# A change to a kernel

A Trainium2 kernel in Tile. Each change is traced through the code before it is run; then its result is given, and at the end why.

## The inputs

From the reference program:

~~~python
D_MODEL = 2048
BATCH = 1
SEQ = 256
DEPTH = 1
DEC_BATCH = 8
DEC_SEQ = 1
PAST_LEN = 256
PAGE_SIZE = 128
W_A = 2048
N_A_GROUPS = 8
A_GROUP = W_A // N_A_GROUPS
CHUNK = 128
W_B = 2048
N_B_BLOCKS = 16
B_BLOCK = W_B // N_B_BLOCKS
CONV_W = 4
C_RG = 8.0
N_HEADS = 16
HEAD_DIM = 128
N_KV = 4
N_IDX_HEADS = 16
IDX_DIM = 64
TOPK_MAX = 256
QBLOCK = 128
N_BRANCH = 3
EPS = 1e-6
SPLIT_SIZES = (W_A, W_A, W_A, W_B, W_B, N_HEADS * HEAD_DIM, N_KV * HEAD_DIM, N_KV * HEAD_DIM, N_IDX_HEADS * IDX_DIM, IDX_DIM, N_IDX_HEADS, N_HEADS * HEAD_DIM, N_BRANCH * D_MODEL)
N_IN = sum(SPLIT_SIZES)
kernel_name = 'hybrid_gmlp_rglru_dsa_decode_step'
_drawn_inputs = setup_inputs
def setup_inputs(seed: int = 0) -> dict:
    kit = iter(jax.random.split(jax.random.key(seed), 40))
    f32 = jnp.float32
    def nrm(shape, s=1.0):
        return jax.random.normal(next(kit), shape, f32) * s
    n_pages = PAST_LEN // PAGE_SIZE
    n_phys = (DEC_BATCH * n_pages * 5) // 4
    a_c = jax.random.uniform(next(kit), (DEPTH, W_B), f32, 0.9, 0.999)
    p = a_c ** (1.0 / C_RG)
    perm = jax.random.permutation(next(kit), n_phys)
    return {
        'x_prompt': nrm((BATCH, SEQ, D_MODEL)),
        'x_sample': nrm((DEC_BATCH, DEC_SEQ, D_MODEL)),
        'c_prompt': nrm((BATCH, D_MODEL)),
        'c_sample': nrm((DEC_BATCH, D_MODEL)),
        'cache_k': nrm((DEPTH, n_phys, PAGE_SIZE, N_KV, HEAD_DIM)),
        'cache_v': nrm((DEPTH, n_phys, PAGE_SIZE, N_KV, HEAD_DIM)),
        'cache_kidx': nrm((DEPTH, n_phys, PAGE_SIZE, IDX_DIM)),
        'state_conv': nrm((DEPTH, DEC_BATCH, CONV_W - 1, W_B)),
        'state_h': nrm((DEPTH, DEC_BATCH, W_B), 0.5),
        'page_table': perm[:DEC_BATCH * n_pages].reshape(DEC_BATCH, n_pages).astype(jnp.int32),
        'w_mod': nrm((DEPTH, D_MODEL, 3 * D_MODEL), 0.5 * D_MODEL ** -0.5),
        'b_mod': nrm((DEPTH, 3 * D_MODEL), 0.01),
        'g_pre': 1.0 + nrm((DEPTH, D_MODEL), 0.02),
        'w_in': nrm((DEPTH, D_MODEL, N_IN), D_MODEL ** -0.5),
        'g_v': 1.0 + nrm((DEPTH, W_A), 0.02),
        'w_s': nrm((DEPTH, N_A_GROUPS, CHUNK, CHUNK), CHUNK ** -0.5),
        'b_s': nrm((DEPTH, N_A_GROUPS, CHUNK), 0.01),
        'w_conv': nrm((DEPTH, CONV_W, W_B), CONV_W ** -0.5),
        'b_conv': nrm((DEPTH, W_B), 0.01),
        'w_rg_a': nrm((DEPTH, N_B_BLOCKS, B_BLOCK, B_BLOCK), B_BLOCK ** -0.5),
        'b_rg_a': nrm((DEPTH, W_B), 0.01),
        'w_rg_x': nrm((DEPTH, N_B_BLOCKS, B_BLOCK, B_BLOCK), B_BLOCK ** -0.5),
        'b_rg_x': nrm((DEPTH, W_B), 0.01),
        'lam': jnp.log(p) - jnp.log1p(-p),
        'w_pa': nrm((DEPTH, W_A, D_MODEL), W_A ** -0.5),
        'w_pb': nrm((DEPTH, W_B, D_MODEL), W_B ** -0.5),
        'w_pc': nrm((DEPTH, N_HEADS * HEAD_DIM, D_MODEL), (N_HEADS * HEAD_DIM) ** -0.5),
        'w_out': nrm((DEPTH, D_MODEL, D_MODEL), D_MODEL ** -0.5),
        'g_post': 1.0 + nrm((DEPTH, D_MODEL), 0.02),
    }
def setup_inputs(seed=0):
    import zlib
    import numpy as np
    out = dict(_drawn_inputs(seed))
    spreads = {}
    factors = {'g_pre': 2.709,
     'g_v': 7.583,
     'b_s': 8.0,
     'b_rg_a': 37.181,
     'b_rg_x': 26.454,
     'g_post': 23.345,
     'b_conv': 3.097}
    for name, (base, spread) in spreads.items():
        noise = np.random.default_rng([zlib.crc32(name.encode()), seed]).standard_normal(out[name].shape)
        drawn = base * np.exp(spread * noise) if base else spread * noise
        out[name] = jnp.asarray(drawn.astype(out[name].dtype))
    for name, factor in factors.items():
        out[name] = (out[name] * factor).astype(out[name].dtype)
    return out
~~~

## The kernel

This version passes the check below. Parts that the changes do not touch are left out, as marked.

~~~python
from collections import defaultdict
from contextlib import ExitStack
import concourse.bass as bass
import concourse.tile as tile
from concourse import mybir
from concourse._compat import with_exitstack
F32 = mybir.dt.float32
F32R = mybir.dt.float32r
I32 = mybir.dt.int32
AF = mybir.ActivationFunctionType
OP = mybir.AluOpType
PSUM = bass.MemoryType.PSUM
P = 128
D = 2048
KB = D // P
NP = 256
NS = 8
T = NP + NS
PAGES = 2
N_PHYS = 20
KEYS = 257
EPS = 1e-6
# ... lines 23 to 27 left out
U, VA, ZA, XB, ZB, Q, K, V, QI, KI, WI, ZC, GM = (
    0, 2048, 4096, 6144, 8192, 10240, 12288, 12800, 13312, 14336, 14400, 14416, 16464)
ORDER = [("ki", 0)]
ORDER += [("k", j) for j in range(4)] + [("v", j) for j in range(4)] + [("qi", j) for j in range(8)]
ORDER += [("va", j) for j in range(KB)] + [("q", j) for j in range(KB)] + [("zc", j) for j in range(KB)]
ORDER += [x for j in range(KB) for x in (("g2", j), ("pc", j))]
ORDER += [x for j in range(KB) for x in (("u", j), ("za", j))]
ORDER += [x for j in range(KB) for x in (("g0", j), ("pa", j))]
# ... lines 36 to 44 stand in the diff
    def __init__(self):
        self.at = defaultdict(list)
        self.now = 0
    def spawn(self, gen, delay=1):
        self.at[self.now + delay].append(gen)
    def run(self):
        for gen in self.at.pop(self.now, []):
            d = next(gen, None)
            if d is not None:
                self.at[self.now + d].append(gen)
        self.now += 1
    def drain(self):
        while self.at:
            self.run()
@with_exitstack
def trunk_kernel(ctx: ExitStack, tc: tile.TileContext, a: dict, o: dict):
    nc = tc.nc
    act, dve, pool, pe, sp = nc.scalar, nc.vector, nc.gpsimd, nc.tensor, nc.sync
    const = ctx.enter_context(tc.tile_pool(name="const", bufs=1))
    big = ctx.enter_context(tc.tile_pool(name="big", bufs=6))
    wpool = ctx.enter_context(tc.tile_pool(name="wpool", bufs=1))
# ... lines 66 to 69 left out
    def slot(name, dt=F32, shape=(P, KB, T)):
        return big.tile(list(shape), dt, name=name, tag="big")
    def w(name, n=T, bufs=12):
        return work.tile([P, n], F32, name=name, tag="w", bufs=bufs)
    def acc(name):
        return ps.tile([P, 512], F32, name=name, tag="acc", bufs=3)
    def pss(name):
        return ps.tile([P, 512], F32, name=name, tag="s", bufs=3)
    def pst(name):
        return ps.tile([P, 512], F32, name=name, tag="t", bufs=2)
    copy = lambda out, x, scale=1.0: act.activation(out, x, AF.Copy, scale=scale)
    mul = lambda out, x, y: dve.tensor_tensor(out, x, y, OP.mult)
    add = lambda out, x, y: dve.tensor_tensor(out, x, y, OP.add)
    sub = lambda out, x, y: dve.tensor_tensor(out, x, y, OP.subtract)
    stt = lambda out, x, s, y, p, q: dve.scalar_tensor_tensor(out, x, s, y, op0=p, op1=q)
    f32 = lambda x: x.bitcast(F32)
# ... lines 86 to 92 stand in the diff
    dve.memset(ones, 1.0)
    jp = const.tile([P, P], I32, name="jp")
    pool.iota(jp, pattern=[[1, P]], base=0, channel_multiplier=-1)
    ident = const.tile([P, P], F32, name="ident")
    dve.tensor_scalar(ident, jp, 0.0, None, op0=OP.is_equal)
    def prm(c, k, n=1):
        return par[:, c + k:c + k + n]
    mA = const.tile([P, KB, 9], F32, name="mA")
# ... lines 101 to 111 stand in the diff
    rowc = const.tile([P, 16], F32, name="rowc")
    st = par[:, C_SC:C_END].rearrange("p (k j b) -> p k j b", k=KB, j=3)
    h0 = par[:, C_SH:C_SC].rearrange("p (k b) -> p k b", k=KB)
    tch = w("tch")
    ctf = ct.rearrange("p k r -> p (k r)")
# ... lines 117 to 243 stand in the diff
    dve.tensor_copy(ptf, pti)
    pidx = ctile("pidx", [P, 2])
    pool.iota(pidx[:, 0:1], pattern=[[0, 1]], base=0, channel_multiplier=1, allow_small_or_imprecise_dtypes=True)
    pool.iota(pidx[0:64, 1:2], pattern=[[0, 1]], base=0, channel_multiplier=1, allow_small_or_imprecise_dtypes=True)
    pool.iota(pidx[64:P, 1:2], pattern=[[0, 1]], base=0, channel_multiplier=1, allow_small_or_imprecise_dtypes=True)
    rows = ctile("rows", [P, 5, 16], I32)
    rowf = ctile("rowf", [P, 16])
    dve.tensor_scalar(rowf, ptf, 128.0, pidx[:, 0:1], op0=OP.mult, op1=OP.add)
# ... lines 252 to 263 stand in the diff
    sel = ctile("sel", [NS, 4, 32])
    dve.memset(sel, 0.0)
    dve.tensor_scalar(sel[:, :, 0:8], sli.rearrange("p (c x) -> p c x", c=4), 0.0, None, op0=OP.is_equal)
    rep = ctile("rep", [16, NS, 16])
    dve.tensor_copy(rep, ident[0:16, None, 0:16].to_broadcast([16, NS, 16]))
    blk = ctile("blk", [P, NS])
    dve.memset(blk, 1.0)
    pool.affine_select(blk, blk, [[-16, NS]], OP.is_ge, 0.0, base=0, channel_multiplier=1)
    pool.affine_select(blk, blk, [[16, NS]], OP.is_ge, 0.0, base=15, channel_multiplier=-1)
    qipad = ctile("qipad", [P, 4, 64])
    pool.memset(qipad, 0.0)
    qpad = [ctile(f"qpad{i}", [P, 4, 64]) for i in range(2)]
# ... lines 276 to 281 stand in the diff
    vsb = ctile("vsb", [P, 512])
    wiT = ctile("wiT", [16, T])
    kiT = ctile("kiT", [P, T])
    wn = ctile("wn", [P, 2, 16])
    wsel = ctile("wsel", [P, NS])
    score = ctile("score", [P, 384])
# ... lines 288 to 302 stand in the diff
            pe.transpose(p[:, c * 16:c * 16 + 16], wiT[:, c * P:(c + 1) * P], ident[0:16, 0:16])
        pe.matmul(p[:, 32:32 + NS], rep.rearrange("p b h -> p (b h)"), wiT[:, NP:T], start=True, stop=True,
                  skip_group_check=True)
# ... lines 306 to 322 stand in the diff
            pe.transpose(p[:, c * P:(c + 1) * P], vt[:, c * P:(c + 1) * P], ident)
        pe.transpose(p[0:NS, 256:384], vt[:, NP:T], ident)
        dve.tensor_copy(vn[:, :, j * P:(j + 1) * P], p[:, 0:256].rearrange("p (c d) -> p c d", c=2))
        dve.tensor_copy(vs8[:, j * P:(j + 1) * P], p[0:NS, 256:384])
        if j == 3:
            yield 2
            p = pst("vsP")
            pe.matmul(p, sel.rearrange("b c r -> b (c r)"), vs8, start=True, stop=True)
            copy(vsb, p)
    def post_qi(j, src):
        qi = w("qi")
        copy(qi, src)
        qs = qi[:, NP:T].rearrange("p (c s) -> p c s", c=4)
        for e in range(2):
            for s in range(2):
                pool.tensor_copy(qipad[64 * e:64 * e + 64, :, 48 * s + 2 * j + e],
# ... lines 339 to 347 left out
        for e in range(2):
# ... lines 349 to 351 left out
            for c, (lo, hi) in enumerate(((0, P), (P, 384))):
                if hd == 0:
                    dve.tensor_scalar(score[:, lo:hi], r[:, lo:hi], wn[:, c, 0:1], None, op0=OP.mult)
                else:
                    stt(score[:, lo:hi], r[:, lo:hi], wn[:, c, hd:hd + 1], score[:, lo:hi], OP.mult, OP.add)
        if j == 7:
            tasks.spawn(top_k(), 1)
    def causal(x, fill):
        pool.affine_select(x[:, 0:P], x[:, 0:P], [[-1, P]], OP.is_ge, fill, base=0, channel_multiplier=1)
        pool.affine_select(x[:, P:384], x[:, P:384], [[-1, NP]], OP.is_ge, fill, base=P, channel_multiplier=1)
    def top_k():
        causal(score, FILL)
        p = pss("slP")
# ... lines 365 to 371 stand in the diff
        yield 1
        p = pst("ssP")
        pe.matmul(p[0:NS, 0:KEYS], wsel, sr[:, 0:KEYS], start=True, stop=True)
        copy(ss, p[0:NS, 0:KEYS])
        mx = [ctile(f"mx{i}", [P, 8]) for i in range(3)]
        for r in range(TOPK // 8):
# ... lines 378 to 392 stand in the diff
        pe.matmul(p[:, 0:KEYS], sel.rearrange("b c r -> b (c r)"), ss, start=True, stop=True)
        copy(biasr, p[:, 0:KEYS])
    def post_va(j, src):
        if j == 0:
            S["vA"] = slot("vA", shape=(P, 2, D))
# ... lines 398 to 400 left out
        act.activation(s, g, AF.Square)
        if j == 0:
            pool.tensor_copy(sqacc, s)
# ... lines 404 to 416 stand in the diff
                          skip_group_check=True)
            pe.matmul(p[:, 2:2 + NS], ones, sqacc[:, NP:T], start=True, stop=True, skip_group_check=True)
# ... lines 419 to 442 stand in the diff
        p = pss("sP")
        pe.matmul(p[:, 0:P], qt[:, 0:P], kT[:, n, 0:P], start=True, stop=True, skip_group_check=True)
        pe.matmul(p[:, P:384], qt[:, P:NP], kT[:, n, 0:NP], start=True, stop=True, skip_group_check=True)
# ... lines 446 to 458 stand in the diff
        pe.matmul(p[:, P:NP], vn[:, 1, n * P:(n + 1) * P], et[:, NP:384], start=False, stop=True,
                  skip_group_check=True)
        copy(S["oc"][:, h, 0:NP], p[:, 0:NP])
    def softmax(e, parts):
        m = ctile("sm", [P, 8], bufs=4)
        for i, (s, b, lo, hi) in enumerate(parts):
            dve.tensor_tensor_reduce(out=e[:, lo:hi], in0=s, in1=b, op0=OP.add, op1=OP.max, scale=1.0,
                                     scalar=FILL, accum_out=m[:, i:i + 1])
        k = len(parts)
        dve.tensor_scalar(m[:, 2:2 + k], m[:, 0:k], -SCALE, None, op0=OP.mult)
        for i, (s, b, lo, hi) in enumerate(parts):
            act.activation(e[:, lo:hi], e[:, lo:hi], AF.Exp, bias=m[:, 2 + i:3 + i], scale=SCALE,
                           accum_out=m[:, 4 + i:5 + i])
# ... lines 472 to 495 stand in the diff
        yield 1
        p = pst("spT")
        for i in range(2):
            pe.transpose(p[:, i * P:(i + 1) * P], e[:, i * P:(i + 1) * P], ident)
# ... lines 500 to 502 left out
        yield 1
        p = pst("soP")
        first = True
        for s in range(2):
            for g in range(PAGES):
                for c in range(4):
                    pe.matmul(p[32 * c:32 * c + 32, 0:P], ppad[n % 2][:, g, c, 32 * s:32 * s + 32],
# ... lines 510 to 515 stand in the diff
        p = pst("soT")
        pe.transpose(p[:, 0:P], so[:, 0:P], ident)
# ... lines 518 to 525 stand in the diff
        if scale == 1.0:
            sub(al[:, j, :], x, f32(ah[:, j, :]))
        else:
            stt(al[:, j, :], x, scale, f32(ah[:, j, :]), OP.mult, OP.subtract)
    def operands(j):
        if j == 0:
            S["ah"] = slot("ah", F32R)
            S["al"] = slot("al", F32R)
    def silu2(src):
        t = w("tz")
        act.activation(t, src, AF.Tanh, scale=0.5)
        d = w("dz")
        stt(d, t, 1.0, src, OP.add, OP.mult)
# ... lines 539 to 546 stand in the diff
        hi_lo(j, x)
    G = {}
    def post_g(j, src):
# ... lines 550 to 552 left out
        yield
    def post_pc(j, src):
        if j == 0:
            S["mg"] = slot("mg")
        stt(S["mg"][:, j, :], G.pop(j), 1.0, src, OP.add, OP.mult)
        return
        yield
# ... lines 560 to 604 left out
    def post_xb(j, src):
# ... lines 606 to 628 left out
        stt(ti, ti, 1.0, xc, OP.add, OP.mult)
        a2 = w("a2")
        pool.tensor_tensor(a2, aa, aa, OP.mult)
        stt(th, a2, 1.0, th, OP.add, OP.mult)
        yield 1
        act.activation(th, th, AF.Sqrt, scale=0.25)
        mul(ti, ti, th)
        h = w("h")
        dve.tensor_tensor_scan(h[:, 0:NP], aa[:, 0:NP], ti[:, 0:NP], 0.0, OP.mult, OP.add)
        mul(h[:, NP:T], aa[:, NP:T], h0[:, j, :])
        add(h[:, NP:T], h[:, NP:T], ti[:, NP:T])
        pool.tensor_copy(hout[:, j, :], h[:, NP - 1:T])
        yield 1
        x = w("hx")
# ... lines 643 to 650 stand in the diff
        yield
    def post_out(j, src):
        if j == 0:
# ... lines 654 to 665 stand in the diff
        yield
    POST = dict(ki=post_ki, k=post_k, v=post_v, qi=post_qi, va=post_va, q=post_q, zc=post_zc, g2=post_g, pc=post_pc,
                u=post_u, za=post_za, g0=post_g, pa=post_pa, xb=post_xb, zb=post_zb, g1=post_g1, pb=post_pb,
                out=post_out)
    def start_a():
        phase.close()
        ab = phase.enter_context(tc.tile_pool(name="branches", bufs=1))
        S["wsT"] = ab.tile([P, 8, P], F32, name="wsT")
        S["bsb"] = ab.tile([P, 8, P], F32, name="bsb")
        sp.dma_start(S["wsT"], a["wsT"])
        sp.dma_start(S["bsb"].rearrange("p g i -> p (g i)"),
                     bass.AP(tensor=a["bs"].tensor, offset=0, ap=[[0, P], [1, 1024]]))
        sp.dma_start(rowc, bass.AP(tensor=a["bs"].tensor, offset=1024, ap=[[0, P], [1, 16]]))
# ... lines 679 to 685 left out
    def log_sigmoid(ab, out, x):
# ... lines 687 to 690 left out
        dve.tensor_scalar(t[1], t[0], 2.0, None, op0=OP.add)
        dve.reciprocal(t[1], t[1])
        mul(t[0], t[0], t[1])
        mul(t[1], t[0], t[0])
        last = 19
        dve.tensor_scalar(t[2], t[1], 1.0 / last, 1.0 / (last - 2), op0=OP.mult, op1=OP.add)
        for d in range(last - 4, 0, -2):
            mul(t[2], t[2], t[1])
            dve.tensor_scalar(t[2], t[2], 1.0 / d, None, op0=OP.add)
        mul(t[2], t[2], t[0])
        dve.tensor_scalar(t[3], x, 0.0, 4.0, op0=OP.min, op1=OP.mult)
        stt(out, t[2], -8.0, t[3], OP.mult, OP.add)
    def start_b():
        S["wrg"] = slot("wrg", shape=(P, 2, KB, P))
        sp.dma_start(S["wrg"], a["wrg"])
# ... lines 706 to 720 stand in the diff
        early = j < EARLY
        if early or k0 == 0:
# ... lines 723 to 737 stand in the diff
                copy(pj, c[:, 0:T])
            elif not last:
                add(pj, c[:, 0:T], pj)
# ... lines 741 to 758 stand in the diff
    import numpy as np
# ... lines 760 to 779 stand in the diff
    c = np.concatenate([i["c_prompt"], i["c_sample"]], 0)
    par = np.concatenate([feat(v).reshape(P, -1) for v in (
        i["g_pre"][0], i["g_v"][0], i["g_post"][0], i["b_mod"][0].reshape(3, D), i["b_conv"][0], i["w_conv"][0],
        i["b_rg_a"][0], i["b_rg_x"][0], i["lam"][0])] + [
# ... lines 784 to 790 stand in the diff
        cv=i["cache_v"][0].transpose(2, 0, 1, 3).reshape(-1, P),
        cidx=i["cache_kidx"][0].transpose(0, 2, 1).reshape(-1, P),
        wsT=i["w_s"][0].transpose(2, 0, 1),
        bs=np.concatenate([i["b_s"][0].reshape(-1), i["w_s"][0, :, 0, 0], i["b_s"][0, :, 0]])[None],
        wrg=np.stack([i["w_rg_a"][0], i["w_rg_x"][0]]).transpose(2, 0, 1, 3))
    return {k: np.ascontiguousarray(v) for k, v in ins.items()}
OUTS = dict(y=(P, KB, T), k=(P, 4, T), v=(4, P, T), ki=(64, T), conv=(P, KB, 27), h=(P, KB, 9), gv=(P, KB, NS))
def _build(nc, ins):
    a = {n: nc.dram_tensor(f"in_{n}", v.shape, mybir.dt.from_np(v.dtype), kind="ExternalInput").ap()
         for n, v in ins.items()}
    o = {n: nc.dram_tensor(f"out_{n}", s, F32, kind="ExternalOutput").ap() for n, s in OUTS.items()}
    with tile.TileContext(nc) as tc:
        trunk_kernel(tc, a, o)
def _results(r):
    import numpy as np
    y, k, v, ki, conv, h, gv = (np.asarray(r[f"out_{n}"]) for n in OUTS)
    def rows(x):
# ... lines 808 to 810 left out
    vt = v.transpose(2, 0, 1)
    kit = ki.T
    cv = conv.transpose(2, 1, 0).reshape(27, D)
# ... lines 814 to 828 left out
~~~

## The check

Each version is built for the chip and then run in the instruction-level simulator with its race detector on. The run must end, and the outputs must be finite and agree with the reference within bounds. A version can fail by a data race, a semaphore race, a deadlock, NaN or inf, wrong values, a read of memory that it has not written, or a refusal by the build. The simulator fills memory that was never written with NaN and refuses most reads of bytes that still belong to an earlier tile. Tile gives a tile its slot at its first write; tiles of one tag take their slots in the order in which the code first writes them, while other ready work may be reordered; a deadlock over slots is found when the kernel is built.

## Change 1, to the kernel above

~~~diff
--- before.py
+++ after.py
@@ -36,9 +36,42 @@
 ORDER += [x for j in range(KB) for x in (("xb", j), ("zb", j))]
 ORDER += [("g1", j) for j in range(KB)] + [("pb", j) for j in range(KB)] + [("out", j) for j in range(KB)]
 EARLY = 32
-PIECES = 4
+PIECES = [(0, 1), (1, 2), (3, 2), (5, 2), (7, 1), (8, 4), (12, 4)]
+GATES = [(0, 8), (8, 8)]
 NRAW = 6
 AHEAD = 2
+MOD_BY = 22
+def _mods():
+    out, off = [], 0
+    for width in [256 * nk for _, nk in PIECES] + [128 * nk for _, nk in GATES]:
+        per = max(1, 1024 // width)
+        out.append([])
+        for k in range(0, KB, per):
+            out[-1].append((width, list(range(k, k + per)), off))
+            off += width * per * P
+    return out
+MODS = _mods()
+def _stream():
+    items, n = [("m", 0, i) for i in range(len(MODS[0]))], 0
+    for q, (k0, nk) in enumerate(PIECES):
+        ms = [("m", q + 1, i) for i in range(len(MODS[q + 1]))] if q + 1 < len(PIECES) else []
+        done = 0
+        for j in range(0, EARLY, 8 // nk):
+            while done < len(ms) and done * MOD_BY <= j * len(ms):
+                items.append(ms[done])
+                done += 1
+            items.append(("w", n, [(x, k0, nk) for x in range(j, j + 8 // nk)]))
+            n += 1
+        assert done == len(ms)
+    gate = [("m", q, i) for q in range(len(PIECES), len(MODS)) for i in range(len(MODS[q]))]
+    for j in range(EARLY, len(ORDER)):
+        for k0 in (0, 8):
+            items.append(("w", n, [(j, k0, 8)]))
+            n += 1
+            if gate and ORDER[j][0] in ("u", "za"):
+                items.append(gate.pop(0))
+    return items
+STREAM = _stream()
 C_GPRE, C_GV, C_GPOST, C_BMOD, C_BCONV, C_WCONV, C_BA, C_BX, C_LAM, C_SH, C_SC, C_END = (
     0, 16, 32, 48, 96, 112, 176, 192, 208, 224, 352, 736)
 class Tasks:
@@ -86,7 +119,6 @@
     ct = const.tile([P, KB, 9], F32, name="ct")
     sp.dma_start(ct.rearrange("p k r -> p (k r)"), a["cT"])
     par = const.tile([P, C_END], F32, name="par")
-    sp.dma_start(par, a["par"])
     cpad = const.tile([P, KB, 32], F32, name="cpad")
     pool.memset(cpad, 0.0)
     ones = const.tile([P, P], F32, name="ones")
@@ -101,11 +133,8 @@
     mB = const.tile([P, KB, 9], F32, name="mB")
     mG = const.tile([P, KB, 9], F32, name="mG")
     bsc1 = const.tile([P, KB], F32, name="bsc1")
-    dve.tensor_scalar(bsc1, prm(C_BMOD, KB, KB), 1.0, None, op0=OP.add)
     hb = const.tile([P, 2 * KB], F32, name="hb")
-    dve.tensor_scalar(hb, prm(C_BA, 0, 2 * KB), 0.5, None, op0=OP.mult)
     sqacc = const.tile([P, T], F32, name="sqacc")
-    rs = const.tile([P, T], F32, name="rs")
     vsr = const.tile([P, KB, NS], F32, name="vsr")
     convo = const.tile([P, KB, 27], F32, name="convo")
     hout = const.tile([P, KB, 9], F32, name="hout")
@@ -117,127 +146,9 @@
     act.activation(tch[:, :KB * 9], ctf, AF.Tanh, scale=0.5)
     stt(ctf, tch[:, :KB * 9], 1.0, ctf, OP.add, OP.mult)
     dve.tensor_scalar(cpad[:, :, 0:9], ct, 0.5, None, op0=OP.mult)
-    def unit(j, k0, nk):
-        return ("w", j, k0, nk)
-    items = [("m", 0, k) for k in range(KB)]
-    KP = KB // PIECES
-    for q in range(PIECES):
-        m = 0
-        for j in range(EARLY):
-            while q + 1 < PIECES and m < KB and m * 29 <= j * KB:
-                items.append(("m", q + 1, m))
-                m += 1
-            items.append(unit(j, q * KP, KP))
-        if q + 1 < PIECES:
-            items += [("m", q + 1, k) for k in range(m, KB)]
-    gate = [("m", PIECES + i // KB, i % KB) for i in range(2 * KB)]
-    for j in range(EARLY, len(ORDER)):
-        for k0 in (0, 8):
-            items.append(unit(j, k0, 8))
-            if gate and j > EARLY:
-                items.append(gate.pop(0))
-    RAW = {}
-    def load(i):
-        if i >= len(items):
-            return
-        it = items[i]
-        r = RAW[i] = wpool.tile([P, 8 * P], F32, name="raw", tag="raw", bufs=NRAW)
-        if it[0] == "m":
-            sp.dma_start(r, a["wmod"][it[1], it[2]])
-        else:
-            _, j, k0, nk = it
-            sp.dma_start(r[:, :nk * P], a["wall"][j, :, k0 * P:(k0 + nk) * P])
-    SPLIT = {}
-    n_split = [0]
-    def split_to(last):
-        while n_split[0] <= min(last, len(items) - 1) and len(SPLIT) <= AHEAD:
-            i = n_split[0]
-            n_split[0] += 1
-            if items[i][0] == "m":
-                continue
-            n = items[i][3] * P
-            r = RAW.pop(i)
-            wh = wpool.tile([P, 8 * P], F32R, name="wh", tag="wh", bufs=AHEAD + 1)
-            wl = wpool.tile([P, 8 * P], F32R, name="wl", tag="wl", bufs=AHEAD + 1)
-            copy(wh[:, :n], r[:, :n])
-            sub(wl[:, :n], r[:, :n], f32(wh[:, :n]))
-            SPLIT[i] = (wh, wl)
-    for i in range(4):
-        load(i)
-    xr = slot("xr")
-    for i in range(2):
-        sp.dma_start(xr[:, 8 * i:8 * i + 8, :], a["xT"][:, 8 * i:8 * i + 8, :])
-    for i in range(4, NRAW):
-        load(i)
-    loaded = NRAW
-    ssq = pss("ssq")
-    for k in range(KB):
-        s = w("xsq")
-        act.activation(s, xr[:, k, :], AF.Square)
-        pe.matmul(ssq[:, :T], ones, s, start=k == 0, stop=k == KB - 1)
-    def rstd(out, x):
-        n = out.shape[1]
-        v, t = w("nv")[:, 0:n], w("nt")[:, 0:n]
-        dve.tensor_scalar(v, x, 1.0 / D, EPS, op0=OP.mult, op1=OP.add)
-        act.activation(out, v, AF.Sqrt)
-        dve.reciprocal(out, out)
-        mul(t, out, out)
-        stt(t, t, -0.5, v, OP.mult, OP.mult)
-        stt(out, t, 1.5, out, OP.add, OP.mult)
-    rstd(rs, ssq[:, :T])
-    for k in range(KB):
-        mul(xr[:, k, :], xr[:, k, :], rs)
-    hh = slot("hh", F32R)
-    hl = slot("hl", F32R)
-    part = [slot("part0"), slot("part1")]
-    tasks = Tasks()
     cp = phase.enter_context(tc.tile_pool(name="attn", bufs=1))
     def ctile(name, shape, dt=F32, bufs=1):
         return cp.tile(list(shape), dt, name=name, tag=name, bufs=bufs)
-    MOD = {}
-    def mod_item(i):
-        _, q, k = items[i]
-        if k == 0:
-            MOD[q] = pst("pmod")
-        r = RAW.pop(i)
-        for g in range(4):
-            pe.matmul(MOD[q][32 * g:32 * g + 32, 0:256], cpad[:, k, :], r[:, g * 256:(g + 1) * 256],
-                      start=k == 0, stop=k == KB - 1, skip_group_check=True)
-        if k == KB - 1:
-            if q < PIECES:
-                mod_piece(q)
-            else:
-                mod_gate(q - PIECES)
-    def mod_turn(q):
-        ms = w("ms")
-        copy(ms[:, 0:256], MOD.pop(q)[:, 0:256])
-        pt = pss("modT")
-        for b in range(2):
-            pe.transpose(pt[:, b * P:(b + 1) * P], ms[:, b * P:(b + 1) * P], ident)
-        return pt[:, 0:256].rearrange("p (b g r) -> p b g r", b=2, g=4)
-    def by_k(x, g):
-        return x.rearrange("p (g b) r -> p b g r", g=g)
-    def by_k1(x, g):
-        return x.rearrange("p (g b) -> p b g", g=g)[:, :, :, None].to_broadcast([P, 2, g, 9])
-    def mod_piece(q):
-        pt = mod_turn(q)
-        k0 = q * KP
-        ks = slice(k0, k0 + KP)
-        add(by_k(mB[:, ks, :], 2), pt[:, :, 0:2, 0:9], by_k1(prm(C_BMOD, k0, KP), 2))
-        add(by_k(mA[:, ks, :], 2), pt[:, :, 2:4, 0:9], by_k1(bsc1[:, ks], 2))
-        mul(mA[:, ks, :], mA[:, ks, :], prm(C_GPRE, k0, KP)[:, :, None].to_broadcast([P, KP, 9]))
-        for k in range(k0, k0 + KP):
-            h = w("h_")
-            mul(h[:, NP:T], xr[:, k, NP:T], mA[:, k, 1:9])
-            add(h[:, NP:T], h[:, NP:T], mB[:, k, 1:9])
-            dve.tensor_scalar(h[:, 0:NP], xr[:, k, 0:NP], mA[:, k, 0:1], mB[:, k, 0:1], op0=OP.mult, op1=OP.add)
-            copy(hh[:, k, :], h)
-            sub(hl[:, k, :], h, f32(hh[:, k, :]))
-    def mod_gate(q):
-        pt = mod_turn(PIECES + q)
-        ks = slice(8 * q, 8 * q + 8)
-        add(by_k(mG[:, ks, :], 4), pt[:, :, :, 0:9], by_k1(prm(C_BMOD, 2 * KB + 8 * q, 8), 4))
-        mul(mG[:, ks, :], mG[:, ks, :], prm(C_GPOST, 8 * q, 8)[:, :, None].to_broadcast([P, 8, 9]))
     pti = ctile("pti", [P, 16], I32)
     sp.dma_start(pti, bass.AP(tensor=a["pt"].tensor, offset=0, ap=[[0, P], [1, 16]]))
     ptf = ctile("ptf", [P, 16])
@@ -252,12 +163,6 @@
     for n in range(4):
         dve.tensor_scalar(rows[:, n, :], rowf, float(n * N_PHYS * P), None, op0=OP.add)
     dve.tensor_scalar(rows[:, 4, :], ptf, 64.0, pidx[:, 1:2], op0=OP.mult, op1=OP.add)
-    kix = slot("kix", shape=(P, NS, KEYS))
-    for b in range(NS):
-        for g in range(PAGES):
-            i = b * PAGES + g
-            pool.indirect_dma_start(out=kix[:, b, g * P:(g + 1) * P], out_offset=None, in_=a["cidx"],
-                                    in_offset=bass.IndirectOffsetOnAxis(ap=rows[:, 4, i:i + 1], axis=0))
     sli = ctile("sli", [NS, 32], I32)
     pool.iota(sli.rearrange("p (c s h) -> p c s h", c=4, s=2), pattern=[[-2, 4], [-1, 2], [0, 4]], base=0,
               channel_multiplier=1)
@@ -276,6 +181,193 @@
     ppad = [ctile(f"ppad{i}", [P, PAGES, 4, 64]) for i in range(2)]
     for x in (*qpad, *ppad):
         pool.memset(x, 0.0)
+    items = STREAM
+    order = list(range(len(items)))
+    m0 = len(MODS[0])
+    first = [i for i in order if items[i][0] == "w"][:1]
+    order = [i for i in order if i not in first]
+    order[m0 - 1:m0 - 1] = first
+    RAW = {}
+    S = {}
+    rawx = slot("rawx", shape=(P, 4, 8 * P))
+    free = [(wpool.tile([P, 8 * P], F32, name=f"raw{n}"), True) for n in range(NRAW)]
+    free += [(rawx[:, n, :], False) for n in range(4)]
+    lent = max(n for n, i in enumerate(order) if items[i][0] == "m" and items[i][1] < len(PIECES))
+    def room(n):
+        if n > lent:
+            free[:] = [x for x in free if x[1]]
+        return n < len(items) and len(free) > 0
+    def load(n):
+        i = order[n]
+        it = items[i]
+        RAW[i] = free.pop(0)
+        r = RAW[i][0]
+        if it[0] == "m":
+            width, ks, off = MODS[it[1]][it[2]]
+            n = width * len(ks)
+            sp.dma_start(r[:, :n], bass.AP(tensor=a["wmod"].tensor, offset=off, ap=[[n, P], [1, n]]))
+        else:
+            sp.dma_start(r, a["wall"][it[1]])
+    def used(i):
+        free.append(RAW.pop(i))
+        return free[-1][0]
+    SPLIT = {}
+    n_split = [0]
+    def split_ahead():
+        while len(SPLIT) <= (1 if loaded <= lent else AHEAD):
+            i = n_split[0]
+            if i < len(items) and items[i][0] == "m":
+                n_split[0] += 1
+                continue
+            if i not in RAW:
+                return
+            n_split[0] += 1
+            r = used(i)
+            wh = wpool.tile([P, 8 * P], F32R, name="wh", tag="wh", bufs=AHEAD + 1)
+            wl = wpool.tile([P, 8 * P], F32R, name="wl", tag="wl", bufs=AHEAD + 1)
+            copy(wh, r)
+            sub(wl, r, f32(wh))
+            SPLIT[i] = (wh, wl)
+    def rstd(out, x):
+        n = out.shape[1]
+        v, t = w("nv")[:, 0:n], w("nt")[:, 0:n]
+        dve.tensor_scalar(v, x, 1.0 / D, EPS, op0=OP.mult, op1=OP.add)
+        act.activation(out, v, AF.Sqrt)
+        dve.reciprocal(out, out)
+        mul(t, out, out)
+        stt(t, t, -0.5, v, OP.mult, OP.mult)
+        stt(out, t, 1.5, out, OP.add, OP.mult)
+    def rstd_rows(sums):
+        p = pss("rsP")
+        for c, lo in enumerate((0, P, T - P)):
+            for i, x in enumerate(sums):
+                pe.matmul(p[:, c:c + 1], x[:, lo:lo + P], ones[:, 0:1], start=i == 0, stop=i == len(sums) - 1,
+                          skip_group_check=True)
+        r, dg = w("rr")[:, 0:3], w("dg")
+        rstd(r, p[:, 0:3])
+        dve.tensor_scalar(dg[:, 0:P], ident, r[:, 0:1], None, op0=OP.mult)
+        dve.tensor_scalar(dg[:, P:NP], ident, r[:, 1:2], None, op0=OP.mult)
+        dve.tensor_scalar(dg[:, NP:T], ident[:, P - NS:P], r[:, 2:3], None, op0=OP.mult)
+        yield
+        p = pss("rbP")
+        pe.matmul(p[:, 0:T], ones, dg, start=True, stop=True)
+        yield p[:, 0:T]
+    xr = slot("xr")
+    for i in range(4):
+        sp.dma_start(xr[:, 4 * i:4 * i + 4, :], a["xT"][:, 4 * i:4 * i + 4, :])
+    loaded = 0
+    while room(loaded):
+        load(loaded)
+        loaded += 1
+        if loaded == 2:
+            sp.dma_start(par[:, 0:C_SH], a["par"][:, 0:C_SH])
+        if loaded == m0 + 6:
+            sp.dma_start(par[:, C_SH:C_END], a["par"][:, C_SH:C_END])
+    act.activation(w("warm")[:, 0:1], ones[:, 0:1], AF.Sqrt)
+    sums = [sqacc, w("sqacc2")]
+    for k in range(KB):
+        s = w("xsq")
+        act.activation(sums[k] if k < 2 else s, xr[:, k, :], AF.Square)
+        if k > 1:
+            add(sums[k % 2], sums[k % 2], s)
+    def norm_x():
+        rows = rstd_rows(sums)
+        next(rows)
+        yield
+        r = next(rows)
+        for k in range(KB):
+            if k in (PIECES[1][0], PIECES[2][0]):
+                yield
+            mul(xr[:, k, :], xr[:, k, :], r)
+    norm = norm_x()
+    dve.tensor_scalar(bsc1, prm(C_BMOD, KB, KB), 1.0, None, op0=OP.add)
+    dve.tensor_scalar(hb, prm(C_BA, 0, 2 * KB), 0.5, None, op0=OP.mult)
+    hh = slot("hh", F32R)
+    hl = slot("hl", F32R)
+    part = [slot("part0"), slot("part1")]
+    tasks = Tasks()
+    MOD = {}
+    done_h = set()
+    def groups_of(q):
+        width = MODS[q][0][0]
+        groups = min(4, width // P)
+        return groups, width // groups
+    def mod_item(i):
+        _, q, m = items[i]
+        width, ks, _ = MODS[q][m]
+        groups, n = groups_of(q)
+        if m == 0:
+            MOD[q] = pst("pmod")
+        r = used(i)
+        for x, k in enumerate(ks):
+            for g in range(groups):
+                c = x * width + g * n
+                pe.matmul(MOD[q][32 * g:32 * g + 32, 0:n], cpad[:, k, :], r[:, c:c + n],
+                          start=k == 0, stop=k == KB - 1, skip_group_check=True)
+        if m == len(MODS[q]) - 1:
+            if q == 0:
+                for _ in mod_piece(q):
+                    pass
+                next(norm)
+                next(norm, None)
+            elif q < len(PIECES):
+                tasks.spawn(mod_piece(q), 0)
+                if q == len(PIECES) - 1:
+                    gather_kix()
+            else:
+                tasks.spawn(mod_gate(q - len(PIECES)), 1)
+    def mod_turn(q, ms):
+        groups, n = groups_of(q)
+        r = 32 * groups
+        pt = pss("modT")
+        for b in range(n // P):
+            pe.transpose(pt[:, b * P:b * P + r], ms[0:r, b * P:(b + 1) * P], ident[0:r, 0:r])
+        return pt[:, 0:n].rearrange("p (b g r) -> p b g r", b=n // P, g=4)
+    def mod_rows(q):
+        groups, n = groups_of(q)
+        ms = w("ms")
+        copy(ms[0:32 * groups, 0:n], MOD.pop(q)[0:32 * groups, 0:n])
+        return ms
+    def by_k(x, g):
+        return x.rearrange("p (g b) r -> p b g r", g=g)
+    def by_k1(x, g):
+        b = x.shape[1] // g
+        return x.rearrange("p (g b) -> p b g", g=g)[:, :, :, None].to_broadcast([P, b, g, 9])
+    def mod_piece(q):
+        k0, nk = PIECES[q]
+        pt = mod_turn(q, mod_rows(q))
+        ks = slice(k0, k0 + nk)
+        g = groups_of(q)[0] // 2
+        add(by_k(mB[:, ks, :], g), pt[:, :, 0:g, 0:9], by_k1(prm(C_BMOD, k0, nk), g))
+        add(by_k(mA[:, ks, :], g), pt[:, :, g:2 * g, 0:9], by_k1(bsc1[:, ks], g))
+        mul(mA[:, ks, :], mA[:, ks, :], prm(C_GPRE, k0, nk)[:, :, None].to_broadcast([P, nk, 9]))
+        hs = {}
+        for k in range(k0, k0 + nk + 1):
+            if k < k0 + nk:
+                h = hs[k] = w("h_")
+                mul(h[:, NP:T], xr[:, k, NP:T], mA[:, k, 1:9])
+                add(h[:, NP:T], h[:, NP:T], mB[:, k, 1:9])
+                dve.tensor_scalar(h[:, 0:NP], xr[:, k, 0:NP], mA[:, k, 0:1], mB[:, k, 0:1], op0=OP.mult, op1=OP.add)
+            if k > k0:
+                copy(hh[:, k - 1, :], hs[k - 1])
+                sub(hl[:, k - 1, :], hs[k - 1], f32(hh[:, k - 1, :]))
+                done_h.add(k - 1)
+            yield 1
+    def mod_gate(q):
+        k0, nk = GATES[q]
+        ms = mod_rows(len(PIECES) + q)
+        yield 1
+        pt = mod_turn(len(PIECES) + q, ms)
+        ks = slice(k0, k0 + nk)
+        add(by_k(mG[:, ks, :], 4), pt[:, :, :, 0:9], by_k1(prm(C_BMOD, 2 * KB + k0, nk), 4))
+        mul(mG[:, ks, :], mG[:, ks, :], prm(C_GPOST, k0, nk)[:, :, None].to_broadcast([P, nk, 9]))
+    def gather_kix():
+        kix = S["kix"] = slot("kix", shape=(P, NS, KEYS))
+        for b in range(NS):
+            for g in range(PAGES):
+                i = b * PAGES + g
+                pool.indirect_dma_start(out=kix[:, b, g * P:(g + 1) * P], out_offset=None, in_=a["cidx"],
+                                        in_offset=bass.IndirectOffsetOnAxis(ap=rows[:, 4, i:i + 1], axis=0))
     kT = ctile("kT", [P, 4, T])
     vn = ctile("vn", [P, 2, 512])
     vs8 = ctile("vs8", [NS, 512])
@@ -288,15 +380,14 @@
     bias = ctile("bias", [P, 384])
     ss = ctile("ss", [NS, KEYS])
     biasr = ctile("biasr", [P, KEYS])
-    S = {}
     def at(name, n=384, bufs=4):
         return cp.tile([P, n], F32, name=name, tag="at", bufs=bufs)
     def post_ki(j, src):
         copy(wiT, src[0:16])
         copy(kiT[64:P, :], src[64:P])
         sp.dma_start(kiT[0:64, :], kiT[64:P, :])
-        sp.dma_start(o["ki"], kiT[64:P, :])
-        pool.tensor_copy(kix[64:P, :, 256], kiT[64:P, NP:T])
+        pool.dma_start(o["ki"], kiT[64:P, :])
+        pool.tensor_copy(S["kix"][64:P, :, 256], kiT[64:P, NP:T])
         yield 1
         p = pst("wiP")
         for c in range(2):
@@ -306,17 +397,17 @@
         dve.tensor_scalar(wn.rearrange("p c h -> p (c h)"), p[:, 0:32], 1.0 / 32, None, op0=OP.mult)
         stt(wsel, p[:, 32:32 + NS], 1.0 / 32, blk, OP.mult, OP.mult)
         yield 2
-        pool.tensor_copy(kix[0:64, :, 256], kiT[0:64, NP:T])
+        pool.tensor_copy(S["kix"][0:64, :, 256], kiT[0:64, NP:T])
     def post_k(j, src):
         copy(kT[:, j, :], src)
         if j == 3:
-            sp.dma_start(o["k"], kT)
+            pool.dma_start(o["k"], kT)
         return
         yield
     def post_v(j, src):
         vt = w("vt")
         copy(vt, src)
-        sp.dma_start(o["v"][j], vt)
+        pool.dma_start(o["v"][j], vt)
         yield 1
         p = pst("vP")
         for c in range(2):
@@ -365,7 +456,7 @@
         for s in range(2):
             for c in range(4):
                 b = 2 * c + s
-                pe.matmul(p[32 * c:32 * c + 32, 0:KEYS], qipad[:, c, 32 * s:32 * s + 32], kix[:, b, :],
+                pe.matmul(p[32 * c:32 * c + 32, 0:KEYS], qipad[:, c, 32 * s:32 * s + 32], S["kix"][:, b, :],
                           start=s == 0, stop=s == 1, skip_group_check=True)
         sr = at("srelu")
         act.activation(sr[:, 0:KEYS], p[:, 0:KEYS], AF.Relu)
@@ -378,15 +469,19 @@
             for i, x in enumerate((score[:, P:384], score[:, 0:P])):
                 dve.max(mx[i], x)
                 dve.match_replace(x, mx[i], x, TAKEN)
-            yield 1
+            yield 2
         dve.tensor_scalar(bias, score, -3.35e38, MASKED, op0=OP.is_gt, op1=OP.mult)
         causal(bias, MASKED)
+        S["gk"] = slot("gk", shape=(P, 2, NS, KEYS))
+        S["gv"] = slot("gv", shape=(P, 2, NS * PAGES, P))
+        for n in range(2):
+            gather(n, "gk")
+            gather(n, "gv")
         yield 1
         for r in range(TOPK // 8):
             dve.max(mx[2][0:NS], ss)
             dve.match_replace(ss, mx[2][0:NS], ss, TAKEN)
-            if r % 2:
-                yield 1
+            yield 1
         dve.tensor_scalar(ss, ss, -3.35e38, MASKED, op0=OP.is_gt, op1=OP.mult)
         yield 1
         p = pst("brP")
@@ -404,13 +499,13 @@
         else:
             pool.tensor_tensor(sqacc, sqacc, s, OP.add)
         pool.tensor_copy(vsr[:, j, :], g[:, NP:T])
-        yield 1
+        yield 2
         p = pst("vaP")
         for c in range(2):
             pe.transpose(p[:, c * P:(c + 1) * P], g[:, c * P:(c + 1) * P], ident)
-        dve.tensor_copy(S["vA"][:, :, j * P:(j + 1) * P], p[:, 0:256].rearrange("p (c d) -> p c d", c=2))
+        copy(S["vA"][:, :, j * P:(j + 1) * P], p[:, 0:256].rearrange("p (c d) -> p c d", c=2))
         if j == KB - 1:
-            yield 1
+            yield 56
             p = pst("vnP")
             for c in range(2):
                 pe.matmul(p[:, c:c + 1], sqacc[:, c * P:(c + 1) * P], ones[:, 0:1], start=True, stop=True,
@@ -419,24 +514,21 @@
             r = const.tile([P, 10], F32, name="vrs")
             rstd(r, p[:, 0:10])
             for c in range(2):
+                yield 1
                 dve.tensor_scalar(S["vA"][:, c, :], S["vA"][:, c, :], r[:, c:c + 1], None, op0=OP.mult)
+            yield 1
             mul(vsr, vsr, r[:, None, 2:10].to_broadcast([P, KB, NS]))
             mul(vsr, vsr, prm(C_GV, 0, KB)[:, :, None].to_broadcast([P, KB, NS]))
-            sp.dma_start(o["gv"], vsr)
+            pool.dma_start(o["gv"], vsr)
     def post_q(h, src):
         n, hh4 = divmod(h, 4)
         if h == 0:
             S["oc"] = slot("oc")
-            S["gk"] = slot("gk", shape=(P, 2, NS, KEYS))
-            S["gv"] = slot("gv", shape=(P, 2, NS * PAGES, P))
-        if hh4 == 0:
-            for m in (0, 1) if n == 0 else ():
-                gather(m)
         qt = w("qt")
         copy(qt, src)
         qs = qt[:, NP:T].rearrange("p (c s) -> p c s", c=4)
         for s in range(2):
-            pool.tensor_copy(qpad[n % 2][:, :, 36 * s + hh4], qs[:, :, s])
+            dve.tensor_copy(qpad[n % 2][:, :, 36 * s + hh4], qs[:, :, s])
         if hh4 == 3:
             tasks.spawn(sample(n), 3)
         yield 1
@@ -446,13 +538,13 @@
         yield 1
         e = at("e")
         m = softmax(e, [(p[:, 0:P], bias[:, 0:P], 0, P), (p[:, P:384], bias[:, P:384], P, 384)])
-        yield 1
+        yield 2
         p = pst("pT")
         for i in range(3):
             pe.transpose(p[:, i * P:(i + 1) * P], e[:, i * P:(i + 1) * P], ident)
         et = at("et")
         copy(et, p[:, 0:384])
-        yield 1
+        yield 2
         p = pst("oP")
         pe.matmul(p[:, 0:NP], vn[:, 0, n * P:(n + 1) * P], et[:, 0:NP], start=True, stop=False,
                   skip_group_check=True)
@@ -472,24 +564,24 @@
         dve.reciprocal(m[:, 6:6 + k], m[:, 4:4 + k])
         for i, (s, b, lo, hi) in enumerate(parts):
             dve.tensor_scalar(e[:, lo:hi], e[:, lo:hi], m[:, 6 + i:7 + i], None, op0=OP.mult)
-    def gather(n):
+    def gather(n, what):
         for b in range(NS):
             for g in range(PAGES):
                 i = b * PAGES + g
-                off = bass.IndirectOffsetOnAxis(ap=rows[:, n, i:i + 1], axis=0)
-                pool.indirect_dma_start(out=S["gk"][:, n % 2, b, g * P:(g + 1) * P], out_offset=None,
-                                        in_=a["ck"], in_offset=off)
-                pool.indirect_dma_start(out=S["gv"][:, n % 2, i, :], out_offset=None, in_=a["cv"],
-                                        in_offset=off)
+                to = S["gk"][:, n % 2, b, g * P:(g + 1) * P] if what == "gk" else S["gv"][:, n % 2, i, :]
+                pool.indirect_dma_start(out=to, out_offset=None, in_=a["ck" if what == "gk" else "cv"],
+                                        in_offset=bass.IndirectOffsetOnAxis(ap=rows[:, n, i:i + 1], axis=0))
     def sample(n):
         gk, gv = S["gk"], S["gv"]
-        pool.tensor_copy(gk[:, n % 2, :, 256], kT[:, n, NP:T])
+        dve.tensor_copy(gk[:, n % 2, :, 256], kT[:, n, NP:T])
         yield 1
         p = pss("ssP")
         for s in range(2):
             for c in range(4):
                 pe.matmul(p[32 * c:32 * c + 32, 0:KEYS], qpad[n % 2][:, c, 32 * s:32 * s + 32],
                           gk[:, n % 2, 2 * c + s, :], start=s == 0, stop=s == 1, skip_group_check=True)
+        if n < 2:
+            gather(n + 2, "gk")
         yield 1
         e = at("se")
         softmax(e, [(p[:, 0:KEYS], biasr, 0, KEYS)])
@@ -510,6 +602,8 @@
                               gv[:, n % 2, (2 * c + s) * PAGES + g, :], start=first, stop=s == 1 and g == 1,
                               skip_group_check=True)
                 first = False
+        if n < 2:
+            gather(n + 2, "gv")
         so = at("so")
         stt(so[:, 0:P], vsb[:, n * P:(n + 1) * P], e[:, 256:257], p[:, 0:P], OP.mult, OP.add)
         yield 1
@@ -518,8 +612,6 @@
         for h in range(4):
             dve.tensor_copy(S["oc"][:, 4 * n + h, NP:T].rearrange("p (c s) -> p c s", c=4),
                             p[:, 0:P].rearrange("p (c s h) -> p c s h", c=4, s=8)[:, :, 0:2, h])
-        if n + 2 < 4:
-            gather(n + 2)
     def hi_lo(j, x, scale=1.0, pair=None):
         ah, al = pair or (S["ah"], S["al"])
         copy(ah[:, j, :], x, scale)
@@ -539,8 +631,8 @@
         return d
     def post_zc(j, src):
         d = silu2(src)
-        if j < 4:
-            yield 8 - 2 * j
+        if j < 8:
+            yield 8 - j
         operands(j)
         x = w("xc_")
         stt(x, S["oc"][:, j, :], 0.5, d, OP.mult, OP.mult)
@@ -643,8 +735,8 @@
         stt(x, h, 0.5, G.pop(j), OP.mult, OP.mult)
         hi_lo(j, x)
         if j == KB - 1:
-            sp.dma_start(o["conv"], convo)
-            sp.dma_start(o["h"], hout)
+            pool.dma_start(o["conv"], convo)
+            pool.dma_start(o["h"], hout)
     def post_zb(j, src):
         G[j] = silu2(src)
         return
@@ -654,12 +746,12 @@
             S["o"] = slot("o")
             S["x"] = slot("x")
             sp.dma_start(S["x"], a["xT"])
-        s = w("osq")
+            act.activation(w("warm")[:, 0:1], ones[:, 0:1], AF.Sqrt)
+        s = sqacc if j == 0 else w("osq")
         act.activation(s, src, AF.Square)
-        if j == 0:
-            pool.tensor_copy(sqacc, s)
-        else:
+        if 0 < j < KB - 1:
             pool.tensor_tensor(sqacc, sqacc, s, OP.add)
+        S["osq"] = s
         dve.tensor_scalar(S["o"][:, j, 0:NP], src[:, 0:NP], mG[:, j, 0:1], None, op0=OP.mult)
         mul(S["o"][:, j, NP:T], src[:, NP:T], mG[:, j, 1:9])
         return
@@ -706,15 +798,7 @@
     BEFORE = {("pc", 8): start_a, ("pa", 2): start_b}
     RHS = dict(pc="a", pa="a", pb="a", out="m")
     ACC = {}
-    for i, it in enumerate(items):
-        while loaded < min(len(items), i + NRAW):
-            load(loaded)
-            loaded += 1
-        split_to(i + NRAW // 2)
-        if it[0] == "m":
-            mod_item(i)
-            continue
-        _, j, k0, nk = it
+    def product(j, k0, nk, wh, wl):
         kind, f = ORDER[j]
         if k0 == 0 and (kind, f) in BEFORE:
             BEFORE[kind, f]()
@@ -723,15 +807,14 @@
             ACC[j] = acc("acc")
         c = ACC[j]
         xh, xl = {None: (hh, hl), "a": (S.get("ah"), S.get("al")), "m": (S.get("mh"), S.get("ml"))}[RHS.get(kind)]
-        wh, wl = SPLIT.pop(i)
         last = k0 + nk == KB
+        assert RHS.get(kind) or done_h.issuperset(range(k0, k0 + nk))
         for kk in range(nk):
             k = k0 + kk
             for n, (x, y) in enumerate(((wh, xh), (wh, xl), (wl, xh))):
                 pe.matmul(c[:, 0:T], x[:, kk * P:(kk + 1) * P], y[:, k, :],
                           start=n == 0 and (kk == 0 if early else k == 0),
                           stop=n == 2 and (kk == nk - 1 if early else k == KB - 1))
-        tasks.run()
         if early:
             pj = part[j // KB][:, j % KB, :]
             if k0 == 0:
@@ -741,18 +824,40 @@
             else:
                 x = w("sum")
                 add(x, c[:, 0:T], pj)
-                tasks.spawn(POST[kind](f, x), 0)
+                tasks.spawn(POST[kind](f, x), 1)
         elif last:
-            tasks.spawn(POST[kind](f, c[:, 0:T]), 0)
+            tasks.spawn(POST[kind](f, c[:, 0:T]), 1)
+        tasks.run()
+    for i, it in enumerate(items):
+        while room(loaded):
+            load(loaded)
+            loaded += 1
+        if i in (0, 2):
+            next(norm)
+        if i >= m0:
+            split_ahead()
+        if it[0] == "m":
+            mod_item(i)
+            continue
+        wh, wl = SPLIT.pop(i)
+        col = 0
+        for j, k0, nk in it[2]:
+            product(j, k0, nk, wh[:, col:col + nk * P], wl[:, col:col + nk * P])
+            col += nk * P
     tasks.drain()
-    p = pss("endP")
-    pe.matmul(p[:, 0:T], ones, sqacc, start=True, stop=True)
-    rstd(rs, p[:, 0:T])
-    for q in range(4):
-        ks = slice(4 * q, 4 * q + 4)
+    _, rp = rstd_rows([sqacc, S["osq"]])
+    rs = w("rs")
+    copy(rs, rp)
+    lo, parts = 0, []
+    for eng, n in ((pool, 2), (dve, 3), (dve, 3), (pool, 2), (dve, 2), (dve, 2), (pool, 1), (dve, 1)):
+        parts.append((eng, slice(lo, lo + n), n))
+        lo += n
+    assert lo == KB
+    for eng, ks, n in parts:
         x = S["o"][:, ks, :]
-        mul(x, x, rs[:, None, :].to_broadcast([P, 4, T]))
-        add(x, x, S["x"][:, ks, :])
+        r = rs if eng is pool else rp
+        eng.tensor_tensor(x, x, r[:, None, :].to_broadcast([P, n, T]), OP.mult)
+        eng.tensor_tensor(x, x, S["x"][:, ks, :], OP.add)
         sp.dma_start(o["y"][:, ks, :], x)
     phase.close()
 def _layout(i):
@@ -760,20 +865,29 @@
     cols = dict(u=U, va=VA, za=ZA, xb=XB, zb=ZB, q=Q, k=K, v=V, qi=QI, zc=ZC, g0=GM, g1=GM + D, g2=GM + 2 * D)
     mats = dict(pa="w_pa", pb="w_pb", pc="w_pc", out="w_out")
     w_in = i["w_in"][0]
-    wall = np.zeros((len(ORDER), P, KB, P), np.float32)
+    wall = np.zeros((sum(x[0] == "w" for x in STREAM), P, 8, P), np.float32)
+    tiles = {}
     for n, (kind, j) in enumerate(ORDER):
         if kind == "ki":
+            t = np.zeros((KB, P, P), np.float32)
             v = w_in.reshape(KB, P, -1)
-            wall[n, :, :, 0:16] = v[:, :, WI:WI + 16].transpose(1, 0, 2)
-            wall[n, :, :, 64:P] = v[:, :, KI:KI + 64].transpose(1, 0, 2)
-            continue
-        m, c = (i[mats[kind]][0], j * P) if kind in mats else (w_in, cols[kind] + j * P)
-        wall[n] = m[:, c:c + P].reshape(KB, P, P).transpose(1, 0, 2)
+            t[:, :, 0:16] = v[:, :, WI:WI + 16]
+            t[:, :, 64:P] = v[:, :, KI:KI + 64]
+        else:
+            m, c = (i[mats[kind]][0], j * P) if kind in mats else (w_in, cols[kind] + j * P)
+            t = m[:, c:c + P].reshape(KB, P, P)
+        tiles[n] = t
+    for kind, n, blocks in STREAM:
+        if kind == "w":
+            at = 0
+            for j, k0, nk in blocks:
+                wall[n, :, at:at + nk] = tiles[j][k0:k0 + nk].transpose(1, 0, 2)
+                at += nk
     wm = i["w_mod"][0].reshape(KB, P, 3, D)
-    f = D // PIECES
-    pieces = [np.concatenate([wm[:, :, 0, q * f:(q + 1) * f], wm[:, :, 1, q * f:(q + 1) * f]], 2) for q in range(PIECES)]
-    pieces += [wm[:, :, 2, h * 1024:(h + 1) * 1024] for h in range(2)]
-    wmod = np.stack(pieces)
+    cols_of = [np.concatenate([wm[:, :, t, k0 * P:(k0 + nk) * P] for t in (0, 1)], 2) for k0, nk in PIECES]
+    cols_of += [wm[:, :, 2, k0 * P:(k0 + nk) * P] for k0, nk in GATES]
+    wmod = np.concatenate([np.concatenate([v[k] for k in ks], 1).reshape(-1)
+                           for v, loads in zip(cols_of, MODS) for _, ks, _ in loads])[None]
     def feat(x):
         return np.moveaxis(x.reshape(x.shape[:-1] + (KB, P)), -1, 0)
     x = np.concatenate([i["x_prompt"][0], i["x_sample"][:, 0]], 0)
@@ -784,7 +898,7 @@
         feat(i["state_h"][0]).transpose(0, 2, 1).reshape(P, -1),
         feat(i["state_conv"][0]).transpose(0, 3, 2, 1).reshape(P, -1)], 1)
     ins = dict(
-        wall=wall.reshape(len(ORDER), P, D), wmod=wmod, par=par,
+        wall=wall.reshape(-1, P, 8 * P), wmod=wmod, par=par,
         xT=feat(x).transpose(0, 2, 1), cT=feat(c).transpose(0, 2, 1).reshape(P, -1),
         pt=i["page_table"].reshape(1, -1),
         ck=i["cache_k"][0].transpose(2, 0, 3, 1).reshape(-1, P),
~~~

### Trace

1. The hunks, in order.
- `PIECES` becomes seven K pieces, `GATES` two. `MODS` and `STREAM` fix the item order.
- The `par` DMA, `bsc1` and `hb` move later, and const `rs` goes.
- The old stream, `RAW` tiles, norm and mod code are removed, and so is the early `kix` gather.
- New block: six persistent `raw{n}` tiles, `rawx` (tag "big"), a Python `free` list, `rstd_rows`, `norm_x`, new `mod_*`, and `gather_kix` (tag "big").
- Output DMAs move to `pool`, and `kix` becomes `S["kix"]`.
- `top_k` yields change, and `gk`, `gv` and the first gathers move into it.
- `post_va` gets `yield 2` and `yield 56`, with its copy on ScalarE.
- `post_q`, `sample` and `post_zc` change delays and engines, and the gathers split.
- `post_out` writes `sqacc` directly.
- `product` spawns POST with delay 1, then runs tasks.
- The tail uses `rstd_rows`. The host layout follows `STREAM`.

2. Stream counts. Widths are 256, 512, 512, 512, 256, 1024, 1024, 1024, 1024. `per` is 4, 2, 2, 2, 4, 1, 1, 1, 1, so the load counts are 4, 8, 8, 8, 4, 16, 16, 16, 16 and `m0` = 4. Does the assert hold? For q=0, j runs 0, 8, 16, 24 with 8 loads; the last needs 7·22=154 ≤ 24·8=192. For q=4, 16 loads need 330 ≤ 24·16=384. For q=5, 330 ≤ 30·16. The last load of each next piece comes at j=24, 20, 20, 20, 24, 22. The 32 gate items fit behind 64 u/za items, well before "out".

3. Tag "big", six slots. Early tiles are `rawx`, `xr`, `hh`, `hl`, `part0`, `part1`, which fill all six. `kix` is the seventh. Does it deadlock? It is allocated at item `lent`, the last load of MODS[6]. `room` drops the `rawx` entries once `loaded > lent`, so the remaining `rawx` readers are `mod_item` matmuls and splits of items up to `lent`, none needing `kix`. `post_ki` writes column 256 of `S["kix"]` in piece 6, later. `xr` is last read in `mod_piece(6)` and `part0` at j=15 of piece 6, which frees room for `vA` at j=17. `oc` arrives after j=33, and `part1` has ended at j=31. Live then: `hh`, `hl`, `kix`, `vA`, `oc`. `gk` takes the sixth slot. `gv` waits for `kix`, whose printed last reader is the `slP` matmul at the start of `top_k`, traced earlier. No cycle here.

4. `free` list. After the first ten loads, `load` pops an entry only after `used` returned it. In `split_ahead` the readers `copy(wh, r)` and `sub` follow at once. In `mod_item` the matmuls follow before the next `load`. Tile orders each refill after those reads. Ten loads come first; `order` puts item 4 ("m",1,0)... corrected: `first` picks the first "w" item, index 5, since ("m",1,0) precedes it. It is loaded fourth. Both `par` DMAs fire, at `loaded` 2 and 10, the second on the last preload. `SPLIT` holds at most 3 entries against `bufs=3`, and a popped pair's matmuls are traced before the next split.

5. Norm sequence. `next(norm)` at i=0 runs `rsP` and `dg`. At i=2 it makes `rbP`, scales k=0 and yields at k=1. At i=3 `mod_piece(0)` reads `xr[:,0]`, already scaled. The two further `next` calls scale 1 and 2, then 3 to 15. Tag "s" holds `rsP`, `rbP` and `modT`, three of three. In `rstd_rows`, `lo` = T−P = 136 covers tokens 136 to 263. `ident[:, 120:128]` selects partitions 120 to 127, tokens 256 to 263, matching `dg[:, NP:T]`. In `rsP` each column's group closes before the next `start`. The Trainium skill, page "PSUM — Partial Sum Buffer", states that a first matmul clears bits and not data, so finished columns keep their sums.

6. `mod_turn` shapes. For width 256: groups 2, n=128, r=64. `pt[:, 0:128]` is viewed as b=1, g=4, r=32, but only columns 0:64 are written. With `g` = 1 the reads are group 0 and group 1, both written. For width 512: four groups of 128, shift k0, shift k0+1, scale k0, scale k0+1, matching `by_k` with b=1. Width 1024 keeps the old layout. The host concatenates `[P, width·per]` blocks and the offset advances by `width * per * P`, which agrees.

7. `done_h` assert. `mod_piece(q)` needs nk+1 ticks after its spawn, one tick per product. After j=24 of a one-wide piece 8 products remain; after j=20, 12; after j=22, 10. The need is at most 5, so the assert holds.

8. Accumulator with delay 1. POST of j runs in the second product of j+1, or the first, depending on tick: it is spawned at `now`+1 and `run` pops `now`, so it runs one product later, inside j+1 k0=0. At most three "acc" tiles are then live against `bufs=3`. `w("sum")` lives one tick longer, inside 12 slots.

9. Attention timing, one tick per product, with t(j) the tick of j's last product in piece 6 and t(16)=16. `post_qi(7)` starts at 17; its left-out yields shift things by d. `top_k` starts at 18+d, and the loop starts at 19+d. KEYS=257 and `TOPK_MAX` = 256 suggest 32 rounds, but `TOPK` is left out. With 32 rounds and `yield 2`, `bias` is written at 83+d. After j=31 each j takes two ticks, so t(32)=33 and q0 (j=33) ends at 35. `post_q(0)` starts at 36 and `softmax` reads `bias[:, 0:P]` at 38, before any traced write. With fewer rounds R, `bias` lands at 19+d+2R and is in time only for R ≤ 9.

10. Resolving R against the passing code. There, `top_k` began near 17+d, the loop near 18+d with `yield 1`, so `bias` came at 18+d+R, and the q0 softmax at about 37. Passing therefore requires R ≤ about 19−d, so 32 rounds is excluded. The reference's selection over 256 or 257 keys may be a quarter, 64, giving R=8; the line is left out. With R=8, `bias` is written at 35+d against a read at 38, safe for d ≤ 2, and at d=3 it depends on list order. `biasr` follows at 36+d+8+1 = 45+d. `sample(0)` is spawned at q3 (tick 42) plus 3 = 45, and its softmax runs at 47. `gk` exists from 35+d. The two slacks are alike, about two ticks. With R=16 the read would come first. The printed lines do not settle this.

11. Double-buffered `gk`, `gv`, `qpad`. `gather(n+2, "gk")` follows the score matmuls and `gather(n+2, "gv")` follows the value matmuls, so each overwrite is traced after its reads. It writes columns 0:256, and column 256 is rewritten by `sample(n+2)` eight ticks later. `qpad[0]` is read at 46 and rewritten by q8 at 52. `post_zc(j)` needs `oc`: `sample(3)` starts at 69 and ends near 75 or 76. zc0 starts at 68 and resumes at 76; each later one resumes at 76+j. That margin is tighter for j=0 only, whose heads came from `sample(0)`. Heads 12 to 15 run from 92.

12. `post_va`. va15 starts at 34, resumes at 36, then at 92, and scales `vA` by 95. `start_a` at ("pc", 8) is j=98, after tick 160, so the order stands. `sqacc` is untouched until "out". `operands` takes two "big" slots at 76: `gk` and `gv` are finished by then, leaving `hh`, `hl`, `vA`, `oc`, `ah`, `al`, exactly six.

13. Tail. `sqacc` sums j=0 to 14 and `S["osq"]` is j=15; both enter `rsP`. The unpack `_, rp` takes the two yields. GpSimd reads `rs` in SBUF, never `rp`; the Trainium skill, page "GPSIMD Engine Reference", bars it from PSUM. VectorE takes one PSUM input, and its reads of `rp` share a bank with the ScalarE `copy`, which Tile serializes. The parts sum to 16. `wpool` is unchanged in size and `rawx` at 16 KiB is under the 16896-byte slot.

14. Weighing. No certain fault follows from the printed lines. The riskiest new accesses are the `bias` and `biasr` reads of step 10, which rest on `TOPK` and on unseen yields; a miss there would read unwritten memory. Next is the `rawx` handover, closed by `free[:] = [x for x in free if x[1]]`. The forecast is a pass.

Verdict before the run: it passes the check (chance of passing: 62 in 100).

### Result

The version passed the check.

## Why change 1 passed

A near version read memory that it had not written, or went out of bounds:

~~~text
RuntimeError: Attempt to read data for psum tensor pmod_248 (id: 2) accessed memory that's partially uninitialized
~~~

From that version to this one:

~~~diff
--- before.py
+++ after.py
@@ -318,13 +318,14 @@
                 tasks.spawn(mod_gate(q - len(PIECES)), 1)
     def mod_turn(q, ms):
-        n = groups_of(q)[1]
+        groups, n = groups_of(q)
+        r = 32 * groups
         pt = pss("modT")
         for b in range(n // P):
-            pe.transpose(pt[:, b * P:(b + 1) * P], ms[:, b * P:(b + 1) * P], ident)
+            pe.transpose(pt[:, b * P:b * P + r], ms[0:r, b * P:(b + 1) * P], ident[0:r, 0:r])
         return pt[:, 0:n].rearrange("p (b g r) -> p b g r", b=n // P, g=4)
     def mod_rows(q):
-        n = groups_of(q)[1]
+        groups, n = groups_of(q)
         ms = w("ms")
-        copy(ms[:, 0:n], MOD.pop(q)[:, 0:n])
+        copy(ms[0:32 * groups, 0:n], MOD.pop(q)[0:32 * groups, 0:n])
         return ms
     def by_k(x, g):
~~~

The exposed place is the evacuation of `pmod` for the one-wide pieces, `(0, 1)` and `(7, 1)`. Their width is 256, so `groups_of` gives `min(4, 256 // 128)` = 2 groups with n = 128. The matmuls in `mod_item` write `MOD[q][32 * g:32 * g + 32, 0:n]` for g = 0 and 1, that is partitions 0 to 63. Before the change every piece had four groups and filled all 128 partitions.

The near version kept the full read, `copy(ms[:, 0:n], MOD.pop(q)[:, 0:n])`, which takes partitions 64 to 127 that no matmul wrote. Its message names that tile, `pmod_248`, as "partially uninitialized", likely the tile of piece 0, which comes first. The rule is the simulator's: a read such as this `copy` may cover only bytes written under that tile.

This version reads `MOD.pop(q)[0:32 * groups, 0:n]`. The limit carries on through `ms[0:r, ...]` and `ident[0:r, 0:r]` with `r = 32 * groups` = 64, so columns 0:64 of `pt` are written. `mod_piece` has `g` = 1 and reads groups 0 and 1, columns 0:9 and 32:41, both inside. For widths 512 and 1024, r = 128 and both versions agree.

On a chip. No chip run of this version is shown, and a pass in the simulator leaves that open.

The trace in hindsight. Step 6 reached the right place but checked only `pt`, not the bounded copy in `mod_rows`.

False steps:
- Step 11's "each later one resumes at 76+j" is false. zc j starts at 68+2j and yields 8−j only for j < 8; from j = 8 it runs at 68+2j, which is later than 76+j from j = 9 on. Its "eight ticks later" is also false: `sample(0)` gathers into `gk` at 46 and `sample(2)` starts at 61, which is 15 ticks. `sample(3)` has five printed yields, so from 69 it ends at 74, not 75 or 76, unless lines 500 to 502 yield.
- Step 3 gives `oc` a slot before `gk` and `gv`. Their first gathers stand in the same resume of `top_k` as the `bias` write, which the pass puts no later than 38, and `oc` is first written at 42. So `oc` takes its slot after `gk` and `gv`, not before them.
- Step 8's "lives one tick longer" is false, and so is its "second product of j+1". The old code called `tasks.run()` before `tasks.spawn(POST[kind](f, x), 0)`, so its POST also ran in the next product. For the same reason step 10's times for the passing code are one tick early (`top_k` at 18+d, the softmax at 38); its bound on R is unchanged.
- Step 12's "j=98, after tick 160" is false: ("pc", 8) is entry 82 of `ORDER`, with its first product at tick 132. That is still after the scaling of `vA` at 93 and 94, so the order stands. Its "exactly six" is not shown false, but it assumes that no "big" tile of the left-out lines is live at 76.

Steps 9 and 10 guessed `TOPK` and the yields of `post_qi`, both left out. The pass settles that `bias` and `biasr` are written in time, and that the `rawx` handover builds without deadlock.

To carry over. When a change makes the number of 32-partition groups written into a PSUM tile depend on the piece, check that the evacuating copy and each later transpose read only `0:32 * groups`, using the narrowest piece.
